# A change to a kernel

A Trainium2 kernel in raw Bass. Each change is traced through the code before it is run; then its result is given, and at the end why.

## The inputs

From the reference program:

~~~python
D_MODEL = 2048
BATCH = 1
SEQ = 256
DEPTH = 1
N_MIXERS = 2
N_HEADS = 16
HEAD_DIM = 128
N_KV_GROUPS = 4
HEADS_PER_GROUP = N_HEADS // N_KV_GROUPS
CMP_BLOCK = 32
CMP_STRIDE = 16
CMP_HIDDEN = 2 * HEAD_DIM
SEL_BLOCK = 64
SEL_TOPK = 16
WINDOW = 512
Q_BLOCK = 128
N_GATES = 3
KV_WIDTH = N_KV_GROUPS * HEAD_DIM
NSA_IN_COLS = N_HEADS * HEAD_DIM + 6 * KV_WIDTH + N_GATES * N_HEADS
REL_BUCKETS = 32
REL_MAX_DIST = 128
SSM_GROUP = 16
SSM_GROUPS = D_MODEL // SSM_GROUP
SSM_STATE = 64
D_FF = ((8 * D_MODEL + 2) // 3 + 255) // 256 * 256
N_NSA_LAYERS = (DEPTH + N_MIXERS - 1) // N_MIXERS
N_S5_LAYERS = DEPTH // N_MIXERS
RMS_EPS = 1e-6
NEG_INF = -1e30
FORCE_SCORE = 1e9
CHUNK = 64
MLSTM_HEADS = 8
MLSTM_WIDTH = D_MODEL
MLSTM_HEAD_DIM = MLSTM_WIDTH // MLSTM_HEADS
QK_CONV_WIDTH = 4
POOL_GROUPS = 4
POOL_WIDTH = D_MODEL // 2
POOL_GROUP_DIM = POOL_WIDTH // POOL_GROUPS
POOL_WINDOWS = (2, 4, 8, 16)
_drawn_inputs = setup_inputs
def setup_inputs(seed=0):
    out = dict(first_inputs(seed))
    for name, value in second_inputs(seed + 1).items():
        if name != "x":
            out[name + "_2"] = value
    return out
def setup_inputs(seed=0):
    import zlib
    import numpy as np
    out = dict(_drawn_inputs(seed))
    spreads = {}
    factors = {'mix_norm_g': 3.259,
     'cmp_pos_k': 7.917,
     'mlstm_i_bias_2': 64.0,
     'qk_conv_b_2': 8.0,
     'mlstm_norm_w_2': 3.088,
     'ffn_norm_g': 4.253,
     'cmp_pos_v': 2.715}
    for name, (base, spread) in spreads.items():
        noise = np.random.default_rng([zlib.crc32(name.encode()), seed]).standard_normal(out[name].shape)
        drawn = base * np.exp(spread * noise) if base else spread * noise
        out[name] = jnp.asarray(drawn.astype(out[name].dtype))
    for name, factor in factors.items():
        out[name] = (out[name] * factor).astype(out[name].dtype)
    return out
~~~

## The kernel

This version passes the check below. Parts that the changes do not touch are left out, as marked.

~~~python
import math
from contextlib import ExitStack, contextmanager
import numpy as np
import concourse.bass as bass
from concourse import mybir
F32 = mybir.dt.float32
F32R = mybir.dt.float32r
ACT = mybir.ActivationFunctionType
ALU = mybir.AluOpType
P = 128
S = 256
D = 2048
TT = S // P
KT = D // P
HEADS, GROUPS, DH = 16, 4, 128
HPG = HEADS // GROUPS
CB, CS = 32, 16
NC = (S - CB) // CS + 1
# ... lines 19 to 21 left out
CH = 2 * DH
MH, MD = 8, 256
# ... lines 24 to 27 left out
BLK, FT = 512, 4
HB, HT = BLK // 2, FT // 2
CC = 1024
NB = KT // 2
ND = FKT // 2
RING = 4
AHEAD = 3
NUP = FF // BLK
# ... lines 36 to 44 stand in the diff
C_ML = C_DOWN + 4 * ND
# ... lines 46 to 59 stand in the diff
O_SEL, O_CMP, O_WIN = 0, TRI, TRI + 32
PCOLS = O_WIN + TRI
Q_CONV, K_CONV, N_W, P_SC, P_W = 0, 20, 40, 44, 46
P_BAND = P_W + TT * PG
CUR = P_BAND + TT * S
MIX, FFN, FINAL, PRE, POST = range(5)
# ... lines 66 to 70 left out
class Pos:
    def __init__(self, base, i=0, n=0):
        if isinstance(i, int):
            base, i, n = base + i * n, 0, 0
        assert n % RING == 0
        self.base, self.i, self.n = base, i, n
    def at(self, j):
        return self.base + j if self.n == 0 else self.i * self.n + (self.base + j)
    def slot(self, j):
        return (self.base + j) % RING
    def lap(self, j):
        lap = (self.base + j) // RING
        return lap if self.n == 0 else self.i * (self.n // RING) + lap
    def exists(self, j):
        return self.n != 0 or self.base + j < CHUNKS
    def after_first_lap(self, j):
        return self.n != 0 or self.base + j >= RING
# ... lines 88 to 90 left out
    def link(self, instruction):
        self.k += 1
        instruction.then_inc(self.done, 1)
        base = self.start + self.k
        self.engine.wait_ge(self.done, base if isinstance(self.i, int) else self.i * self.per + base)
# ... lines 96 to 104 left out
def program(nc, d):
    ctx = ExitStack()
    def sb(name, shape, dt=F32, scope=ctx):
        return scope.enter_context(nc.sbuf_tensor(name, shape, dt))
    def sem(name):
        return ctx.enter_context(nc.semaphore(name))
    raw = [sb(f"raw{n}", [P, CC]) for n in range(RING)]
    w_hl = [sb(f"w_hl{n}", [P, 2, CC], F32R) for n in range(RING)]
    x_hl = sb("x_hl", [P, KT, 2, S], F32R)
# ... lines 114 to 120 left out
    cross = sb("cross", [P, HT, S])
    rms = sb("rms", [P, 5, S + TT])
    rtmp = sb("rtmp", [P, S + TT])
    with ExitStack() as s1:
        k_all = sb("k_all", [P, GROUPS, KC + 2 * S], scope=s1)
        v_sw = sb("v_sw", [P, 2, TT, GROUPS * DH], scope=s1)
        bias = sb("bias", [P, HEADS, S + TT * NC], scope=s1)
        gate = sb("gate", [P, HEADS, 3, TT], scope=s1)
        g_sig = sb("g_sig", [3 * HEADS, S], scope=s1)
        q_t = sb("q_t", [P, HPG, S], scope=s1)
# ... lines 131 to 137 left out
        hid_in = sb("hid_in", [GROUPS * NC, 2, CH], scope=s1)
        hid = sb("hid", [P, 2, 2, GROUPS * NC], scope=s1)
        with ExitStack() as s1a:
            ohd = sb("ohd", [BUCKETS + 1, 2 * S], scope=s1a)
            u_row = sb("u_row", [HEADS, 2 * S], scope=s1a)
# ... lines 143 to 150 stand in the diff
            prob_t = sb("prob_t", [P, 2, TRI], scope=s1c)
            prob_ct = sb("prob_ct", [NC, S], scope=s1c)
            bias_g = sb("bias_g", [P, HPG, S + TT * NC], scope=s1c)
            top = sb("top", [P, 3, TT], scope=s1c)
            ntop = sb("ntop", [P, 3, TT], scope=s1c)
# ... lines 156 to 165 stand in the diff
            cur = sb("cur", [P, CUR], scope=s3a)
            decay = sb("decay", [P, MH, TRI], scope=s3a)
            emm = sb("emm", [P, TT, MH], scope=s3a)
# ... lines 169 to 178 left out
            g_fm = rtmp[0:2 * MH, 0:S]
# ... lines 180 to 197 left out
    sets = [ctx.enter_context(nc.psum_tensor(f"set{n}", [P, 2 * BLK], F32)) for n in range(2)]
    m_01 = ctx.enter_context(nc.psum_tensor("misc01", [P, 2 * BLK], F32))
# ... lines 200 to 202 left out
    hi_ready, lo_ready = sem("hi_ready"), sem("lo_ready")
    chunks_done = sem("chunks_done")
    taken = sem("taken")
    crossed = sem("crossed")
# ... lines 207 to 215 left out
    blk_in_ready, blk_h_ready, blk_ready = sem("blk_in_ready"), sem("blk_h_ready"), sem("blk_ready")
    hid_ready, hid_done, hid_copied, kvc_sum, kvc_ready = sem("hid_ready"), sem("hid_done"), sem("hid_copied"), sem("kvc_sum"), sem("kvc_ready")
# ... lines 218 to 241 left out
    def sums(unit):
        both = sets[unit % 2][:, :].rearrange("p (f m s) -> p f m s", f=HT, m=2)
# ... lines 244 to 246 left out
    def rows(n, count=FT):
        return row(n).unsqueeze(1).to_broadcast([P, count, S])
    def col(n, t):
# ... lines 250 to 255 stand in the diff
            return Pos(C_ML), B_ML
        unit = B_ML + 1 + 2 * b
        return Pos(C_ML + 1 + b * NB, i, NML), (unit + 12 * i if isinstance(i, int) else i * 12 + unit)
    def ml_set(i, b):
        return (B_ML + (0 if isinstance(i, int) and i == 0 and b == 0 else 1)) % 2
    @block.sync
    def _(sp):
        def load(c, slot):
            sp.dma_start(raw[slot][:, :], d["weights"][c]).then_inc(raw_ready[slot], 16)
# ... lines 265 to 269 left out
        with sp.Fori(1, CHUNKS // RING) as i:
            for n in range(RING):
                sp.wait_ge(lo_ready, i * RING + (n - RING + 1))
                load(i * RING + n, n)
        for c in range(CHUNKS // RING * RING, CHUNKS):
            sp.wait_ge(lo_ready, c - RING + 1)
            load(c, c % RING)
        for n, ready, count in ((0, y_ready, 1), (1, y_ready, 2), (2, y2_ready, 1), (3, y_ready, 3)):
            sp.wait_ge(ready, count)
# ... lines 279 to 281 left out
    def _(pool):
        own = Chain(pool, pool_own)
# ... lines 284 to 294 left out
        pool.dma_start(bias[:, :, 0:S], bass.AP(tensor=u_dram.tensor, offset=0,
                                              ap=[[1, P], [2 * S, HEADS], [1, S]])).then_inc(bias_in, 16)
# ... lines 297 to 303 left out
        def group(gi, first=False, last_group=False):
            for n in range(HPG):
# ... lines 306 to 315 left out
                pr, sh = prob[n % 2], share[n % 2]
                for b, t, lo, w in ((1, 0, O_SEL, P), (1, 1, O_SEL + P, S), (0, 0, O_CMP, NC),
                                    (0, 1, O_CMP + 16, NC), (2, 0, O_WIN, P), (2, 1, O_WIN + P, S)):
# ... lines 319 to 325 stand in the diff
        with pool.Fori(1, GROUPS - 1) as gi:
            group(gi)
        group(GROUPS - 1, last_group=True)
        pool.wait_ge(chunks_done, C_ML)
# ... lines 330 to 332 left out
        pool.wait_ge(decay_ready, MH // 2)
# ... lines 334 to 340 left out
        part = y_t[:, 2 * FT:3 * FT, :]
        own.link(g.tensor_tensor(part, part, rows(POST), ALU.mult))
        g.tensor_tensor(part, part, h[:, 2 * FT:3 * FT, :], ALU.add).then_inc(y2_ready, 1)
    @block.scalar
    def _(act):
        own = Chain(act, act_own)
        a = nc.scalar.activation
        def split(at, j):
            if not at.exists(j):
                return
# ... lines 351 to 357 stand in the diff
                act.wait_ge(taken, unit)
            a(dst, src, ACT.Copy).then_inc(crossed, 1)
        def splits(at, count, extras=None, unit=None, the_set=0):
            for j in range(count):
                split(at, j + AHEAD)
                if unit is not None and j == count // 2:
                    take_cross(at.at(j), unit, sums(the_set)[1], cross[:, :, :])
                if extras and j in extras:
                    extras[j]()
            if unit is not None:
                take_cross(at.at(count), unit + 1, sums(the_set + 1)[1], cross[:, :, :])
        def operand(kt, n):
            gain = gain2[:, kt] if n is None else gains[:, n, kt]
            a(x_hl[:, kt, 0, :], h[:, kt, :], ACT.Copy, scale=gain).then_inc(xh_ready, 1)
# ... lines 372 to 380 left out
        for n in range(4):
# ... lines 382 to 386 left out
            for kt in range(4 * n, 4 * n + 4):
                operand(bass.ds(kt, 1), MIX)
        def square_x(n):
            square(x_sq[n], h[:, 4 * n:4 * n + 4, :], None).then_inc(sq_ready, 1)
        splits(Pos(C_KV), NB, {n: lambda n=n: square_x(n) for n in range(4)} | {7: lambda: root(MIX, 1)}, B_KV)
        splits(Pos(C_KV + NB), NB, None, B_KV + 2)
# ... lines 393 to 415 stand in the diff
            for b, t, lo, w in ((1, 0, O_SEL, P), (1, 1, O_SEL + P, S), (0, 0, O_CMP, NC),
                                (0, 1, O_CMP + 16, NC), (2, 0, O_WIN, P), (2, 1, O_WIN + P, S)):
                last = a(pr[:, lo:lo + w], pr[:, lo:lo + w], ACT.Exp, bias=ntop[:, b, t:t + 1],
                         accum_out=total[n % 2][:, b, t:t + 1])
            last.then_inc(exps_done, 1)
        def take_pt(gi, n):
# ... lines 422 to 427 left out
            a(prob_ct[:, P:S], m[3][0:NC, TRI:BLK], ACT.Copy).then_inc(pt_ready, 1)
        def attention(gi, slot):
            n = slot // 2
            if slot % 2 == 0:
                if real(gi, n - 2):
                    take_pt(gi, n - 2)
                if real(gi, n - 1):
# ... lines 435 to 441 stand in the diff
        def out_operand(n):
            for f in range(FT):
# ... lines 444 to 451 left out
        def up(i, first):
# ... lines 453 to 457 left out
            a(f_hl[:, bass.ds(i * FT, FT), 0, :], f_b[:, :, :], ACT.Copy).then_inc(fh_ready, 1)
# ... lines 459 to 473 left out
        def zg_sigmoid(i):
            act.wait_ge(taken, i * 12 + (B_ML + 13))
            a(t2[:, :, :], t1[:, :, :], ACT.Sigmoid).then_inc(zg_sig, 1)
        def ya_high(i):
            act.wait_ge(ya_made, i + 1)
            a(ya_hl[:, bass.ds(i * FT, FT), 0, :], hn, ACT.Copy).then_inc(yah_ready, 1)
        def mlstm(i, first):
# ... lines 481 to 483 left out
                root(PRE, 4)
            act.wait_ge(taken, ml_block(i, 0)[1] + 2)
# ... lines 486 to 492 stand in the diff
                a(g_t[:, 1, :, :], g_t[:, 1, :, :], ACT.Ln, bias=1.0).then_inc(g2_log, 1)
            def yb_high():
                act.wait_ge(yb_made, i + 1)
                a(yb_hl[:, bass.ds(i * 2, 2), 0, :], t2[:, 2:4, :], ACT.Copy).then_inc(ybh_ready, 1)
# ... lines 497 to 499 left out
            def decays(pair):
                act.wait_ge(decay_arg, 1)
                for k in (2 * pair, 2 * pair + 1):
                    for t in range(TT):
                        part = decay[:, k, t * P:(t + 1) * P + t * P]
# ... lines 505 to 513 left out
            def take_pmt(n):
                act.wait_ge(mpt_done, i * 2 + (n + 1))
                a(pm_t[:, :], m[1][:, 0:TRI], ACT.Copy).then_inc(mpt_ready, 1)
# ... lines 517 to 530 left out
        def merge(i, extras=None):
# ... lines 532 to 540 left out
            a(m_hl[:, bass.ds(i * FT, FT), 0, :], m_t[:, :, :], ACT.Copy).then_inc(mh2_ready, 1)
# ... lines 542 to 562 left out
    def _(dve):
        own = Chain(dve, dve_own)
        v = nc.vector
        tt, stt = v.tensor_tensor, v.scalar_tensor_tensor
        def split(at, j):
# ... lines 568 to 575 stand in the diff
                    urgent[j]()
                split(at, j + AHEAD)
                if half and j == count // 2:
                    dve.wait_ge(chunks_done, at.at(count // 2))
                    half()
                if extras and j in extras:
                    extras[j]()
            dve.wait_ge(chunks_done, at.at(count))
        def psum(number):
            return sets[number % 2][:, :].rearrange("p (f s) -> p f s", f=FT)
        def summed(dst, unit, the_set, no_cross):
            dve.wait_ge(crossed, unit + (1 - no_cross))
            return tt(dst, sums(the_set)[0], cross[:, :, :], ALU.add)
        def halves(dst):
            return [dst[:, h * HT:(h + 1) * HT, :] for h in range(2)]
        def operand(kt, n, count):
            gain = gain2[:, kt] if n is None else gains[:, n, kt]
            dve.wait_ge(xh_ready, count)
            stt(x_hl[:, kt, 1, :], h[:, kt, :], gain, x_hl[:, kt, 0, :].bitcast(F32),
                ALU.mult, ALU.subtract).then_inc(x_ready, 1)
        def variance(count, bank=0, width=S + TT):
            dve.wait_ge(stats_sum, count)
            own.link(v.tensor_scalar(rtmp[:, 0:width], m[bank][:, 0:width], 1.0 / D, EPS, ALU.mult, ALU.add))
            v.reciprocal(rtmp[:, 0:width], rtmp[:, 0:width]).then_inc(var_ready, 1)
# ... lines 600 to 621 left out
        def take(unit, the_set, no_cross, dst, norm, scale=None):
# ... lines 623 to 627 left out
        def take_block(at, unit, the_set, no_cross, dst, norm, scale=None, free=None, **steps):
            low, high = halves(dst)
            def take_low():
                if free:
                    dve.wait_ge(*free)
                take(unit, the_set, no_cross, low, norm, scale)
            splits(at, NB, half=take_low, **steps)
            take(unit + 1, the_set + 1, no_cross, high, norm, scale)
        def take_tokens(number, dsts, norm, width=BLK):
            for t in range(TT):
                last = v.tensor_scalar(dsts[t], sets[number % 2][:, t * width:t * width + dsts[t].shape[-1]],
                                       col(norm, t), None, ALU.mult)
            last.then_inc(taken, 1)
        def relative():
            dve.wait_ge(rel_done, 1)
            v.tensor_copy(u_row[:, :], m[3][0:HEADS, :]).then_inc(u_ready, 1)
        def first_half():
            dve.wait_ge(u_out, 16)
            summed(kv_c[:, 0, 0:HT, :], B_KV, B_KV, 0).then_inc(taken, 1)
# ... lines 647 to 649 left out
        splits(Pos(C_KV), NB, {1: relative, 2: lambda: add_x_squares(0, 1, 2), 4: lambda: add_x_squares(2, 3, 4),
                               5: all_x_squares, 7: lambda: variance(1)}, half=first_half)
        own.link(summed(kv_c[:, 0, HT:, :], B_KV + 1, B_KV + 1, 0))
        dve.wait_ge(rms_ready, 1)
        dve.wait_ge(taken, B_KV + 1)
        tt(kv_c[:, 0, :, :], kv_c[:, 0, :, :], rows(MIX), ALU.mult).then_inc(taken, 1)
        take_block(Pos(C_KV + NB), B_KV + 2, B_KV, 0, kv_c[:, 1, :, :], MIX)
        for n in range(2):
            def blk_input(n=n):
                dve.wait_ge(taken, B_KV + 2 * n + 2)
                if n == 0:
                    dve.wait_ge(small_in, 80)
                for half in range(2):
                    src = kv_c[:, n, :, :].rearrange("p g (c l) -> p l g c", l=CS)[:, :, :, half:half + NC]
                    tt(blk_in[:, half * CS:(half + 1) * CS, :, :], src,
                       pos[:, n, half * CS:(half + 1) * CS].unsqueeze(2).unsqueeze(3)
# ... lines 666 to 675 stand in the diff
                dst = k_all[:, half * HT:(half + 1) * HT, KC:].rearrange("p g (t n s) -> p g n t s", t=TT, n=2)[:, :, n, :, :]
                dve.wait_ge(crossed, unit + 1)
                own.link(tt(dst, sums(unit)[0].rearrange(split_in_two, t=TT),
                            cross[:, :, :].rearrange(split_in_two, t=TT), ALU.add))
# ... lines 680 to 691 stand in the diff
            for t in range(TT):
                last = v.tensor_copy(gate[:, :, :, t],
                                     m[0][:, t * 48:(t + 1) * 48].rearrange("p (b h) -> p h b", b=3))
            own.link(last)
# ... lines 696 to 705 stand in the diff
                          m[2][:, 0:4 * GROUPS * NC]).then_inc(hid_copied, 1)
        def compressed():
            dve.wait_ge(kvc_sum, 1)
            v.tensor_copy(k_all[:, :, 0:NC], m[0][:, 0:GROUPS * NC].rearrange("p (g c) -> p g c", g=GROUPS))
            v.tensor_copy(v_c[:, :, :].rearrange("p g d -> p (g d)"), m[1][0:NC, :]).then_inc(kvc_ready, 1)
        def mask_scores(gi, n):
# ... lines 712 to 723 left out
            whole = m_01[:, :].rearrange("p (t s) -> p t s", t=TT)
# ... lines 725 to 747 left out
        def take_head(gi, n):
            head = gi * HPG + n
            dve.wait_ge(o_done, head + 1)
            halves = "p (t s) -> p t s"
            src = m[1][:, 0:S].rearrange(halves, t=TT)[:, :, ::-1]
            high = o_hl[:, bass.ds(head, 1), 0, :].rearrange("p a (t s) -> p (a t) s", t=TT)
            low = o_hl[:, bass.ds(head, 1), 1, :].rearrange("p a (t s) -> p (a t) s", t=TT)
            own.link(v.tensor_copy(high, src))
            tt(low, src, high.bitcast(F32), ALU.subtract).then_inc(o_ready, 1)
        def heads_out(gi, slots=NB):
# ... lines 758 to 760 left out
                make_share(gi, n - 1)
            if real(gi, n):
                mask_scores(gi, n)
# ... lines 764 to 774 stand in the diff
            tt(h[:, kts, :], sums(number)[1], h[:, kts, :], ALU.add).then_inc(taken, 1)
        def out_operands(n, count):
            dve.wait_ge(taken, count)
            for f in range(FT):
                operand(bass.ds(n * FT + f, 1), FFN, n * FT + (KT + f + 1))
        def out_block(n):
            kts = bass.ds(n * FT, FT)
            tt(h[:, kts, :], psum(B_OUT + n), h[:, kts, :], ALU.add).then_inc(taken, 1)
            out_operands(n, B_OUT + n + 1)
        def first_out():
            dve.wait_ge(chunks_done, C_OUT + 14)
# ... lines 786 to 791 left out
        for n in (2, 3):
            unit = B_OUT + 2 * n - 2
            splits(Pos(C_OUT, n, NB), NB, {1: h_squares(n - 1)},
                   half=lambda n=n, unit=unit: add_to_h(unit, bass.ds(n * FT, HT)))
            add_to_h(unit + 1, bass.ds(n * FT + HT, HT))
            out_operands(n, unit + 2)
        def up(i, first):
            if first:
                splits(Pos(C_UP), NB, {1: h_squares(3), 4: lambda: variance(2)}, half=lambda: summed(
                    f_a[:, 0:HT, :], B_UP, B_UP, NO_CROSS_UP).then_inc(taken, 1))
# ... lines 802 to 814 left out
            kts = bass.ds(i * FT, FT)
            tt(f_hl[:, kts, 1, :], f_b[:, :, :], f_hl[:, kts, 0, :].bitcast(F32), ALU.subtract).then_inc(f_ready, 1)
# ... lines 817 to 821 left out
        for j in range(4):
            unit = B_DOWN + 2 * j
            splits(Pos(C_DOWN + j * ND), ND, final_squares(j - 1) if j else None,
                   half=lambda unit=unit, j=j: add_to_h(unit, bass.ds(j * FT, HT)))
            add_to_h(unit + 1, bass.ds(j * FT + HT, HT))
            dve.wait_ge(taken, unit + 2)
# ... lines 828 to 835 left out
        def zg_times_z(i):
            dve.wait_ge(taken, i * 12 + (B_ML + 13))
# ... lines 838 to 841 left out
        def ya_low(i):
            dve.wait_ge(yah_ready, i + 1)
            kts = bass.ds(i * FT, FT)
            tt(ya_hl[:, kts, 1, :], hn, ya_hl[:, kts, 0, :].bitcast(F32), ALU.subtract).then_inc(ya_ready, 1)
        def mlstm(i, first):
            at, number = ml_block(i, 0)
            the_set = ml_set(i, 0)
            def scale_tokens(dst):
                return [v.tensor_scalar(dst[:, t, :], dst[:, t, :], col(PRE, t), None, ALU.mult) for t in range(TT)][-1]
            if first:
                splits(at, NB, final_squares(3) | {6: lambda: variance(4), 7: second_variance}, half=lambda: summed(
                    t1[:, 0:2, :], number, the_set, NO_CROSS_ML).then_inc(taken, 1))
                own.link(summed(t1[:, 2:4, :], number + 1, the_set + 1, NO_CROSS_ML))
                dve.wait_ge(rms_ready, 4)
                own.link(tt(rms[:, PRE, :], rms[:, PRE, :], rms[:, FINAL, :], ALU.mult))
                scale_tokens(t1)
                tt(t1[:, 2:4, :], t1[:, 2:4, :], rows(PRE, 2), ALU.mult).then_inc(taken, 1)
# ... lines 859 to 864 stand in the diff
                    own.link(summed(t1[:, 0:2, :], number, the_set, NO_CROSS_ML))
                    scale_tokens(t1).then_inc(taken, 1)
                splits(at, NB, {0: lambda: zg_times_z(i - 1), 1: lambda: zg_times_sigmoid(i - 1), 3: lambda: ya_low(i - 1)},
                       half=take_u)
                take(number + 1, the_set + 1, NO_CROSS_ML, t1[:, 2:4, :], PRE)
# ... lines 870 to 879 left out
            def log_forget():
                dve.wait_ge(g2_log, 1)
                stt(g_t[:, 0, :, :], g_pre[:, :, MH:2 * MH], 0.0, g_t[:, 1, :, :], ALU.min, ALU.subtract).then_inc(g2_f, 1)
            def cumulated():
# ... lines 884 to 886 left out
                tt(g_t[:, 2, :, :], g_pre[:, :, 0:MH], sums, ALU.subtract).then_inc(g_ready, 1)
            def row_copy():
                dve.wait_ge(g_row_done, 1)
                v.tensor_copy(g_row, m[2][0:MH, 0:S]).then_inc(g_row_ready, 1)
            def arguments(pair):
                dve.wait_ge(g_bc_done, 1)
                for k in (2 * pair, 2 * pair + 1):
                    src = m[pair][:, (k % 2) * S:(k % 2) * S + S]
                    for t in range(TT):
                        part = slice(t * P, (t + 1) * P + t * P)
# ... lines 897 to 916 left out
            def yb_low():
                dve.wait_ge(ybh_ready, i + 1)
                kts = bass.ds(i * 2, 2)
                tt(yb_hl[:, kts, 1, :], t2[:, 2:4, :], yb_hl[:, kts, 0, :].bitcast(F32), ALU.subtract).then_inc(yb_ready, 1)
# ... lines 921 to 941 left out
            if first:
                extras = {0: z_silu, 1: gate_inputs, 2: take_pooled, 3: log_forget, 4: together(take_mixed, cumulated),
                          6: together(yb_low, row_copy)}
            else:
                extras = {0: z_silu, 2: take_pooled, 4: take_mixed, 6: yb_low}
# ... lines 947 to 1019 left out
        def merge(i, extras=None):
# ... lines 1021 to 1034 left out
            tt(m_t[:, :, :], m_a[:, :, :], m_b[:, :, :], ALU.add).then_inc(mg_made, 1)
            dve.wait_ge(mh2_ready, i + 1)
            kts = bass.ds(i * FT, FT)
            tt(m_hl[:, kts, 1, :], m_t[:, :, :], m_hl[:, kts, 0, :].bitcast(F32), ALU.subtract).then_inc(m_ready, 1)
# ... lines 1039 to 1041 left out
        def out_taken(n, half):
            kt = n * FT + half * HT
            unit = B_WO + 2 * n + half
            summed(out_t[:, kt:kt + HT, :], unit, unit, NO_CROSS_ML).then_inc(taken, 1)
        def first_layer_out(kt):
            stt(h[:, kt, :], h[:, kt, :], gains[:, FINAL, kt:kt + 1], row(FINAL), ALU.mult, ALU.mult)
        for n in range(4):
            splits(Pos(C_WO + n * NB), NB, {j: lambda kt=n * FT + j: first_layer_out(kt) for j in range(FT)} |
                   ({5: lambda n=n: add_squares(sq, 0, 16 + n, n == 1)} if n else {}),
                   half=lambda n=n: out_taken(n, 0))
            out_taken(n, 1)
        variance(5, width=S)
        dve.wait_ge(rms_ready, 5)
        for n in (0, 1, 3):
            dve.wait_ge(y_scaled, n + 1)
            part = y_t[:, n * FT:(n + 1) * FT, :]
            own.link(tt(part, part, rows(POST), ALU.mult))
            tt(part, part, h[:, n * FT:(n + 1) * FT, :], ALU.add).then_inc(y_ready, 1)
    @block.tensor
    def _(pe):
        mm = nc.tensor.matmul
        def await_set(number):
            if isinstance(number, int):
                if number > 1:
                    pe.wait_ge(taken, number - 1)
            else:
                pe.wait_ge(taken, number - 1)
        def block_features(at, j, out, hl, kts, first):
            pe.wait_ge(lo_ready, at.at(j) + 1)
# ... lines 1071 to 1080 left out
        def block_tokens(at, j, out, hl, kts, first):
            pe.wait_ge(lo_ready, at.at(j) + 1)
            w = w_hl[at.slot(j)]
            for k, kt in enumerate(kts):
                for t in range(TT):
                    o = out[:, t * BLK:(t + 1) * BLK]
                    c = slice(k * BLK, (k + 1) * BLK)
                    x = slice(t * P, (t + 1) * P)
                    mm(o, hl[:, kt, 0, x], w[:, 0, c], start=first and k == 0, stop=False, skip_group_check=True)
                    mm(o, hl[:, kt, 0, x], w[:, 1, c], start=False, stop=False, skip_group_check=True)
                    last = mm(o, hl[:, kt, 1, x], w[:, 0, c], start=False, stop=True, skip_group_check=True)
            return last
        def unit_features(at, j, out, hl, kts, first, low_first):
            w = w_hl[at.slot(j)]
            tiles = [(k, kt, f) for k, kt in enumerate(kts) for f in range(HT)]
            def high():
                for k, kt, f in tiles:
                    c = slice(k * HB + f * P, k * HB + (f + 1) * P)
                    last = mm(out[:, f * 2 * S:(f + 1) * 2 * S], w[:, 0, c], hl[:, kt, :, :], start=first and k == 0, stop=low_first,
                              skip_group_check=True)
                return last
            def low():
                pe.wait_ge(lo_ready, at.at(j) + 1)
# ... lines 1104 to 1113 left out
        def unit_tokens(at, j, out, hl, kts, first, low_first):
            w = w_hl[at.slot(j)]
            tiles = [(k, kt, t) for k, kt in enumerate(kts) for t in range(TT)]
            pe.wait_ge(lo_ready, at.at(j) + 1)
            def high():
# ... lines 1119 to 1122 left out
            def low():
# ... lines 1124 to 1130 left out
            high()
            return low()
        def chunk(at, j, wait, emit):
            pe.wait_ge(hi_ready, at.at(j) + 1)
# ... lines 1135 to 1159 stand in the diff
            return lambda kt: (x_ready, count + kt + 1)
        pe.wait_ge(ones_ready, 1)
        for _ in range(WARM_UP):
            mm(m[3][:, 0:P], ones[:, :], ones[:, :], start=True, stop=True)
        def relative():
            pe.wait_ge(small_in, 80)
            pe.wait_ge(consts, 1)
            mm(m[3][0:HEADS, :], rel[:, :], ohd[:, :], start=True, stop=True).then_inc(rel_done, 1)
        def stats(k, bank, count):
            pe.wait_ge(stats_ready, count)
            mm(m[bank][:, 0:S], ones[:, :], stat[:, k, :], start=True, stop=True)
            for t in range(TT):
                last = mm(m[bank][:, S + t:S + t + 1], stat[:, k, t * P:(t + 1) * P], ones[:, 0:1], start=True, stop=True)
            last.then_inc(stats_sum, 1)
# ... lines 1174 to 1206 stand in the diff
            pe.wait_ge(hid_ready, 2)
            for n in range(2):
                for f in range(2):
                    o = (n * 2 + f) * GROUPS * NC
# ... lines 1211 to 1213 left out
        def compressed():
# ... lines 1215 to 1222 left out
        def scores(gi, n):
            if n == 0:
                pe.wait_ge(taken, gi * 2 + (B_Q + 2))
# ... lines 1226 to 1234 left out
            mm(m[1][:, K1:K1 + P], q0, keys[:, KC + P:K1], start=True, stop=True).then_inc(scores_done, 1)
        def transposes(gi, n):
# ... lines 1237 to 1245 left out
            tr(m[3][0:NC, TRI:BLK], pr[:, O_CMP + 16:O_CMP + 16 + NC], ident[:, :]).then_inc(pt_done, 1)
        def values(gi, n):
# ... lines 1248 to 1257 left out
            mm(m[1][:, 0:S], v_cg[:, :], prob_ct[:, :], start=False, stop=True).then_inc(o_done, 1)
        def attention(gi, slot):
# ... lines 1260 to 1263 left out
            else:
                if real(gi, n - 2):
                    values(gi, n - 2)
                if real(gi, n - 1):
# ... lines 1268 to 1274 stand in the diff
        def heads_ready(kt):
            return (o_ready, kt + 1)
        await_set(B_OUT)
        at, slot = Pos(C_OUT), 0
        for block_no, j0, count in ((0, 0, 6), (1, 0, 6), (0, 6, 2), (1, 6, 2)):
            for j in range(j0, j0 + count):
                kts = (2 * j, 2 * j + 1)
                if (block_no, j) == (1, 0):
                    await_set(B_OUT + 1)
# ... lines 1284 to 1290 left out
        def up(i, first):
            gemm(Pos(C_UP, i, 2 * NB), i * 4 + B_UP, B_UP, ready=operand_ready(KT) if first else None,
                 steps={3: lambda: stats(0, 0, 5)} if first else None)
# ... lines 1294 to 1297 left out
        with pe.Fori(0, 2) as i:
            for b in range(2):
                gemm(Pos(C_DOWN + b * ND, i, 2 * ND), i * 4 + (B_DOWN + 2 * b), B_DOWN, n=ND, hl=f_hl,
                     ready=(lambda kt: (f_ready, kt // FT + 1)) if b == 0 else None)
        def mlstm(i, first):
            at, number = ml_block(i, 0)
            def norms():
                stats(0, 0, 13)
                stats(1, 1, 13)
            gemm(at, number, ml_set(i, 0), emit=(unit_tokens, unit_features),
# ... lines 1308 to 1314 stand in the diff
                    last = nc.tensor.transpose(m[3][:, t * 2 * MH:(t + 1) * 2 * MH], g_fm[:, t * P:(t + 1) * P],
                                               ident[0:2 * MH, 0:2 * MH])
                last.then_inc(gt_done, 1)
            def pooled():
                pe.wait_ge(taken, number + 1)
# ... lines 1320 to 1336 left out
            def forget_sums():
# ... lines 1338 to 1340 left out
                mm(m[3][:, MH:2 * MH], tri, g_t[:, 0, 1, :], start=False, stop=True).then_inc(f_done, 1)
# ... lines 1342 to 1353 left out
            gemm(ml_block(i, 1)[0], ml_block(i, 1)[1], ml_set(i, 1),
                 steps={1: pooled, 3: mixed} | ({0: gate_inputs, 4: forget_sums, 5: g_rows} if first else {}))
# ... lines 1356 to 1388 left out
            def head_squares(n):
# ... lines 1390 to 1392 left out
                mm(m[3][:, 0:S], ones[:, :], t2[:, 2 * n, :], start=True, stop=True).then_inc(mn_done, 1)
            gemm(ml_block(i, 4)[0], ml_block(i, 4)[1], ml_set(i, 4),
                 steps={1: lambda: head_scores(0), 3: lambda: head_transposes(0), 4: lambda: head_values(0),
                        5: lambda: head_scores(1), 7: lambda: head_transposes(1)})
            gemm(ml_block(i, 5)[0], ml_block(i, 5)[1], ml_set(i, 5),
                 steps={1: lambda: head_values(1), 2: lambda: head_squares(0), 5: lambda: head_squares(1)})
# ... lines 1399 to 1401 left out
        with pe.Fori(0, 4) as i:
            gemm(Pos(C_MG, i, NMG), i * 8 + B_MG, B_MG)
            gemm(Pos(C_MG + NB, i, NMG), i * 8 + (B_MG + 2), B_MG)
            gemm(Pos(C_MG + 2 * NB, i, NMG), i * 8 + (B_MG + 4), B_MG, hl=ya_hl,
                 ready=lambda kt: (ya_ready, kt // FT + 1))
            gemm(Pos(C_MG + 3 * NB, i, NMG), i * 8 + (B_MG + 6), B_MG, n=NB // 2, hl=yb_hl,
                 ready=lambda kt: (yb_ready, kt // 2 + 1))
        with pe.Fori(0, 2) as i:
            for b in range(2):
                gemm(Pos(C_WO + b * NB, i, 2 * NB), i * 4 + (B_WO + 2 * b), B_WO, hl=m_hl,
                     ready=(lambda kt: (m_ready, kt // FT + 1)) if b == 0 else None)
# ... lines 1413 to 1450 left out
def blocks(w):
    k, n = w.shape
    return w.reshape(k // (2 * P), 2, P, n // BLK, BLK).transpose(3, 0, 2, 1, 4).reshape(n // BLK, k // (2 * P), P, CC)
def halves(w):
    k, n = w.shape
    return w.reshape(k // (4 * P), 4, P, n // BLK, 2, HB).transpose(3, 4, 0, 2, 1, 5).reshape(n // BLK, k // (2 * P), P, CC)
def lay_out(a):
    def vec(x):
        return x.reshape(-1, P).T
    w_in = a["nsa_w_in"][0]
# ... lines 1461 to 1474 stand in the diff
    up = a["ffn_w_in"][0]
    gate_part, value_part = halves(up[:, :FF]), halves(up[:, FF:])
    for j in range(NUP):
        stream += [gate_part[j], value_part[j]]
    stream += list(halves(a["ffn_w_out"][0]))
    w2 = a["w_in_2"][0]
    at = 0
    cols = {}
    for name, width in (("q", D), ("k", D), ("v", D), ("o", D), ("z", D), ("gates", 2 * MH), ("u", len(POOLS) * PG),
                        ("zb", len(POOLS) * PG), ("ga", D), ("gb", D)):
# ... lines 1485 to 1506 left out
    ], axis=2)
# ... lines 1508 to 1529 left out
~~~

## The check

Each version is built for the chip and then run in the instruction-level simulator with its race detector on. The run must end, and the outputs must be finite and agree with the reference within bounds. A version can fail by a data race, a semaphore race, a deadlock, NaN or inf, wrong values, a read of memory that it has not written, or a refusal by the build. The simulator fills memory that was never written with NaN and refuses most reads of bytes that still belong to an earlier tile. The race detector takes semaphore waits and drains, with what follows from them, as order. Queue order serves between TensorE's matmuls and transposes, except in the row-tile case below; on another engine it does not order a compute instruction's write after an earlier compute instruction's read, whatever the distance. It also counts as data races, when nothing orders them, two engines on one PSUM bank and 32-partition quadrant, reads included; two matmuls from different row tiles of one tiling mode into one bank and quadrant; and two Pool instructions in which different Q7 cores both read or both write the same 16 partitions, the cores being counted from each operand's start partition. A wait on an engine's compute instruction covers its earlier compute instructions. Most reads of SBUF or PSUM bytes last written under another tensor's name are refused, padding included.

## Change 1, to the kernel above

~~~diff
--- before.py
+++ after.py
@@ -36,9 +36,9 @@
 NML = 6 * NB
 NMG = 3 * NB + NB // 2
 C_KV = 0
-C_G1 = C_KV + 6 * NB
-C_CMP = C_G1 + 1
-C_Q = C_CMP + 2 * NB
+C_G1 = C_KV + 4 * NB
+C_VC = C_G1 + 1
+C_Q = C_VC + 4 * NB
 C_OUT = C_Q + 4 * NB
 C_UP = C_OUT + 4 * NB
 C_DOWN = C_UP + 2 * NUP * NB
@@ -46,14 +46,16 @@
 C_MG = C_ML + 1 + 4 * NML
 C_WO = C_MG + 4 * NMG
 CHUNKS = C_WO + 4 * NB
-B_KV, B_G1, B_CMP, B_Q = 0, 10, 11, 13
+NARROW = (C_G1, C_ML + NB)
+B_KV, B_G1, B_VC, B_Q = 0, 8, 9, 13
 B_OUT = B_Q + 2 * GROUPS
 B_UP = B_OUT + 6
 B_DOWN = B_UP + 4 * NUP
 B_ML = B_DOWN + 8
 B_MG = B_ML + 1 + 4 * 12
 B_WO = B_MG + 4 * 8
-NO_CROSS_G1, NO_CROSS_UP, NO_CROSS_ML = 2, 8, 16
+NO_CROSS_Q, NO_CROSS_UP, NO_CROSS_ML = 2, 8, 16
+LOW = 64
 TRI = P + S
 KC = 16
 K1 = KC + S
@@ -143,8 +145,7 @@
         with ExitStack() as s1b:
             kv_c = sb("kv_c", [P, 2, GROUPS, S], scope=s1b)
             blk_in = sb("blk_in", [P, CB, GROUPS, NC], scope=s1b)
-            blk_hi = sb("blk_hi", [P, 2, CB, GROUPS * NC], F32R, scope=s1b)
-            blk_lo = sb("blk_lo", [P, 2, CB, GROUPS * NC], F32R, scope=s1b)
+            blk_hl = sb("blk_hl", [P, 2, CB, LOW + GROUPS * NC], F32R, scope=s1b)
         with ExitStack() as s1c:
             o_hl = sb("o_hl", [P, HEADS, 2, S], F32R, scope=s1c)
             prob = [sb(f"prob{n}", [P, PCOLS], scope=s1c) for n in range(2)]
@@ -156,10 +157,12 @@
             total = [sb(f"total{n}", [P, 3, TT], scope=s1c) for n in range(2)]
             share = [sb(f"share{n}", [P, 3, TT], scope=s1c) for n in range(2)]
     with ExitStack() as s2:
+        f_lead = sb("f_lead", [P, 8], scope=s2)
         f_hl = sb("f_hl", [P, FKT, 2, S], F32R, scope=s2)
         f_a = sb("f_a", [P, FT, S], scope=s2)
         f_b = sb("f_b", [P, FT, S], scope=s2)
     with ExitStack() as s3:
+        ya_lead = sb("ya_lead", [P, 8], scope=s3)
         ya_hl = sb("ya_hl", [P, KT, 2, S], F32R, scope=s3)
         yb_hl = sb("yb_hl", [P, 2 * len(POOLS), 2, S], F32R, scope=s3)
         with ExitStack() as s3a:
@@ -250,6 +253,12 @@
         return rms[:, n, S + t:S + t + 1]
     def flat(ap):
         return ap.rearrange("p a b -> p (a b)")
+    def parts(at, j):
+        w, whole = w_hl[at.slot(j)], raw[at.slot(j)][:, :]
+        if at.n == 0 and at.at(j) in NARROW:
+            both = w[:, :, :].rearrange("p a c -> p (a c)").rearrange("p (k a c) -> p k a c", k=KT, a=2)
+            return both[:, :, 0, :], both[:, :, 1, :], whole.rearrange("p (k c) -> p k c", k=KT)
+        return w[:, 0, :], w[:, 1, :], whole
     block = ctx.enter_context(nc.Block())
     def ml_block(i, b):
         if isinstance(i, int) and i == 0 and b == 0:
@@ -319,7 +328,7 @@
                     last = g.tensor_tensor(pr[:, lo:lo + w], pr[:, lo:lo + w],
                                            sh[:, b, t:t + 1].to_broadcast([P, w]), ALU.mult)
                 last.then_inc(probs_ready, 1)
-        pool.wait_ge(taken, B_G1)
+        pool.wait_ge(taken, B_Q)
         pool.wait_ge(kvc_ready, 1)
         load_bias(0)
         group(0, first=True)
@@ -351,7 +360,8 @@
             act.wait_ge(raw_ready[at.slot(j)], (at.lap(j) + 1) * 16)
             if at.after_first_lap(j):
                 act.wait_ge(chunks_done, at.at(j) - (RING - 1))
-            a(w_hl[at.slot(j)][:, 0, :], raw[at.slot(j)][:, :], ACT.Copy).then_inc(hi_ready, 1)
+            high, _, whole = parts(at, j)
+            a(high, whole, ACT.Copy).then_inc(hi_ready, 1)
         def take_cross(done, unit, src, dst):
             act.wait_ge(chunks_done, done)
             if not isinstance(unit, int) or unit > 0:
@@ -393,23 +403,21 @@
         for n in range(2):
             def blk_high(n=n):
                 act.wait_ge(blk_in_ready, 2 * n + 2)
-                a(blk_hi[:, n, :, :].rearrange("p l c -> p (l c)"),
-                  blk_in[:, :, :, :].rearrange("p l g c -> p (l g c)"), ACT.Copy).then_inc(blk_h_ready, 1)
+                a(blk_hl[:, n, :, 0:GROUPS * NC], blk_in[:, :, :, :].rearrange("p l g c -> p l (g c)"),
+                  ACT.Copy).then_inc(blk_h_ready, 1)
             splits(Pos(C_KV + 2 * NB, n, NB), NB, {2: blk_high}, B_KV + 4 + 2 * n)
-        for n in range(2):
-            splits(Pos(C_KV + 4 * NB, n, NB), NB)
         def gate_sigmoid():
             act.wait_ge(taken, B_G1 + 1)
             a(g_sig[:, :], g_sig[:, :], ACT.Sigmoid).then_inc(gates_sig, 1)
+        def hidden_gelu(n):
+            act.wait_ge(taken, B_VC + 2 * n + 2)
+            a(hid_in[:, n, :], hid_in[:, n, :], ACT.Gelu_apprx_tanh).then_inc(hid_ready, 1)
         splits(Pos(C_G1), 1)
-        take_cross(C_G1 + 1, B_G1, sets[B_G1 % 2][0:3 * HEADS, S:2 * S], cross[0:3 * HEADS, 0, :])
-        gate_sigmoid()
+        take_cross(C_G1 + 1, B_G1, sets[B_G1 % 2][LOW:LOW + 3 * HEADS, 0:S], cross[0:3 * HEADS, 0, :])
         for n in range(2):
-            splits(Pos(C_CMP + n * NB), NB)
-            take_cross(C_CMP + (n + 1) * NB, B_CMP + n, sets[(B_CMP + n) % 2][0:GROUPS * NC, CH:2 * CH],
+            splits(Pos(C_VC + 2 * n * NB), 2 * NB, {2: lambda: hidden_gelu(0)} if n else {1: gate_sigmoid})
+            take_cross(C_VC + 2 * (n + 1) * NB, B_VC + 2 * n, m[3 - n][LOW:LOW + GROUPS * NC, 0:CH],
                        cross[0:GROUPS * NC, 0, :])
-            act.wait_ge(taken, B_CMP + n + 1)
-            a(hid_in[:, n, :], hid_in[:, n, :], ACT.Gelu_apprx_tanh).then_inc(hid_ready, 1)
         def exps(gi, n):
             act.wait_ge(masked, gi * HPG + (n + 1))
             pr = prob[n % 2]
@@ -435,7 +443,7 @@
                     exps(gi, n - 1)
         def attentions(gi, slots=NB):
             return {s: lambda s=s: attention(gi, s) for s in range(slots)}
-        splits(Pos(C_Q), NB, None, B_Q, B_Q)
+        splits(Pos(C_Q), NB, {0: lambda: hidden_gelu(1)}, B_Q, B_Q)
         splits(Pos(C_Q + NB), NB, attentions(0), B_Q + 2, B_Q)
         with act.Fori(1, GROUPS - 1) as gi:
             splits(Pos(C_Q + NB, gi, NB), NB, attentions(gi), gi * 2 + (B_Q + 2), B_Q)
@@ -486,7 +494,7 @@
             a(t2[:, 0:2, :], t1[:, 2:4, :], ACT.Sigmoid).then_inc(z_sig, 1)
             if first:
                 splits(Pos(C_ML + NB), 1)
-                take_cross(C_ML + NB + 1, B_ML + 2, sets[(B_ML + 2) % 2][0:2 * MH, S:2 * S], cross[0:2 * MH, 0, :])
+                take_cross(C_ML + NB + 1, B_ML + 2, sets[(B_ML + 2) % 2][LOW:LOW + 2 * MH, 0:S], cross[0:2 * MH, 0, :])
             def softplus():
                 act.wait_ge(g2_pre, 1)
                 own.link(a(g_t[:, 1, :, :], g_t[:, 0, :, :], ACT.Exp))
@@ -568,8 +576,8 @@
             if not at.exists(j):
                 return
             dve.wait_ge(hi_ready, at.at(j) + 1)
-            s = at.slot(j)
-            tt(w_hl[s][:, 1, :], raw[s][:, :], w_hl[s][:, 0, :].bitcast(F32), ALU.subtract).then_inc(lo_ready, 1)
+            high, low, whole = parts(at, j)
+            tt(low, whole, high.bitcast(F32), ALU.subtract).then_inc(lo_ready, 1)
         def splits(at, count, extras=None, urgent=None, half=None):
             for j in range(count):
                 if urgent and j in urgent:
@@ -666,10 +674,8 @@
                        .to_broadcast([P, CS, GROUPS, NC]), ALU.add).then_inc(blk_in_ready, 1)
             def blk_low(n=n):
                 dve.wait_ge(blk_h_ready, n + 1)
-                tt(blk_lo[:, n, :, :].rearrange("p l c -> p (l c)"),
-                   blk_in[:, :, :, :].rearrange("p l g c -> p (l g c)"),
-                   blk_hi[:, n, :, :].rearrange("p l c -> p (l c)").bitcast(F32),
-                   ALU.subtract).then_inc(blk_ready, 1)
+                tt(blk_hl[:, n, :, LOW:], blk_in[:, :, :, :].rearrange("p l g c -> p l (g c)"),
+                   blk_hl[:, n, :, 0:GROUPS * NC].bitcast(F32), ALU.subtract).then_inc(blk_ready, 1)
             def take_keys(half, n=n):
                 unit = B_KV + 4 + 2 * n + half
                 split_in_two = "p g (t s) -> p g t s"
@@ -680,12 +686,11 @@
                 tt(dst, dst, rows(MIX, HT).rearrange(split_in_two, t=TT), ALU.mult).then_inc(taken, 1)
             splits(Pos(C_KV + (2 + n) * NB), NB, {1: blk_input, 3: blk_low}, half=lambda: take_keys(0))
             take_keys(1)
-        for n in range(2):
-            splits(Pos(C_KV + (4 + n) * NB), NB)
-            take_tokens(B_KV + 8 + n, [v_sw[:, n, t, :] for t in range(TT)], MIX)
+        v.memset(blk_hl[:, :, :, GROUPS * NC:LOW].bitcast(F32), 0.0)
         splits(Pos(C_G1), 1)
-        dve.wait_ge(crossed, B_G1 + 1 - NO_CROSS_G1)
+        dve.wait_ge(crossed, B_G1 + 1)
         own.link(tt(g_sig[:, ::-1], sets[B_G1 % 2][0:3 * HEADS, 0:S], cross[0:3 * HEADS, 0, :], ALU.add))
+        own.link(tt(g_sig[:, ::-1], sets[B_G1 % 2][0:3 * HEADS, S:2 * S], g_sig[:, ::-1], ALU.add))
         tt(g_sig[:, ::-1], g_sig[:, ::-1], rms[0:3 * HEADS, MIX, 0:S], ALU.mult).then_inc(taken, 1)
         def gates_out():
             dve.wait_ge(gates_done, 1)
@@ -696,10 +701,11 @@
             tt(gate[:, :, 0, :], gate[:, :, 0, :], valid[:, :].unsqueeze(1).to_broadcast([P, HEADS, TT]),
                ALU.mult).then_inc(gates_ready, 1)
         for n in range(2):
-            splits(Pos(C_CMP + n * NB), NB, {5: gates_out} if n == 0 else None)
-            dve.wait_ge(crossed, B_CMP + n + 1 - NO_CROSS_G1)
-            tt(hid_in[:, n, :], sets[(B_CMP + n) % 2][0:GROUPS * NC, 0:CH], cross[0:GROUPS * NC, 0, :],
-               ALU.add).then_inc(taken, 1)
+            splits(Pos(C_VC + 2 * n * NB), 2 * NB, None if n else {8: gates_out})
+            take_tokens(B_VC + n, [v_sw[:, n, t, :] for t in range(TT)], MIX)
+            dve.wait_ge(crossed, B_G1 + 2 + n)
+            own.link(tt(hid_in[:, n, :], m[3 - n][0:GROUPS * NC, 0:CH], cross[0:GROUPS * NC, 0, :], ALU.add))
+            tt(hid_in[:, n, :], m[3 - n][0:GROUPS * NC, CH:2 * CH], hid_in[:, n, :], ALU.add).then_inc(taken, 1)
         def hidden():
             dve.wait_ge(hid_done, 1)
             v.tensor_copy(hid[:, :, :, :].rearrange("p n f c -> p (n f c)"),
@@ -764,11 +770,11 @@
         def softmaxes(gi, slots=NB):
             return {2 * n + 1: lambda n=n: softmax_step(gi, n) for n in range(slots // 2)}
         q_scale = DH ** -0.5
-        take_block(Pos(C_Q), B_Q, B_Q, NO_CROSS_G1, q_t[:, :, ::-1], MIX, q_scale, extras={3: hidden, 5: compressed})
-        take_block(Pos(C_Q + NB), B_Q + 2, B_Q, NO_CROSS_G1, q_t[:, :, ::-1], MIX, q_scale,
+        take_block(Pos(C_Q), B_Q, B_Q, NO_CROSS_Q, q_t[:, :, ::-1], MIX, q_scale, extras={3: hidden, 5: compressed})
+        take_block(Pos(C_Q + NB), B_Q + 2, B_Q, NO_CROSS_Q, q_t[:, :, ::-1], MIX, q_scale,
                    extras=heads_out(0), urgent=softmaxes(0))
         with own.loop(1, GROUPS - 1, 4 * HPG + 2) as gi:
-            take_block(Pos(C_Q + NB, gi, NB), gi * 2 + (B_Q + 2), B_Q, NO_CROSS_G1, q_t[:, :, ::-1], MIX, q_scale,
+            take_block(Pos(C_Q + NB, gi, NB), gi * 2 + (B_Q + 2), B_Q, NO_CROSS_Q, q_t[:, :, ::-1], MIX, q_scale,
                        extras=heads_out(gi), urgent=softmaxes(gi))
         def add_to_h(number, kts):
             own.link(tt(h[:, kts, :], sums(number)[0], h[:, kts, :], ALU.add))
@@ -859,6 +865,7 @@
                 splits(Pos(C_ML + NB), 1)
                 dve.wait_ge(crossed, B_ML + 3 - NO_CROSS_ML)
                 own.link(tt(g_fm[:, :], sets[(B_ML + 2) % 2][0:2 * MH, 0:S], cross[0:2 * MH, 0, :], ALU.add))
+                own.link(tt(g_fm[:, :], sets[(B_ML + 2) % 2][0:2 * MH, S:2 * S], g_fm[:, :], ALU.add))
                 tt(g_fm[:, :], g_fm[:, :], rms[0:2 * MH, PRE, 0:S], ALU.mult).then_inc(taken, 1)
             else:
                 def take_u():
@@ -1135,25 +1142,27 @@
             if wait:
                 pe.wait_ge(*wait)
             emit().then_inc(chunks_done, 1)
-        def unit(at, j0, number, the_set, n, ready, hl, emit, steps):
-            await_set(number)
+        def unit(at, j0, number, the_set, n, ready, hl, emit, steps, first_wait=None):
+            if first_wait is not None:
+                pe.wait_ge(taken, first_wait)
+            else:
+                await_set(number)
             for j in range(n):
                 kts = range(4 * j, 4 * j + 4)
                 chunk(at, j0 + j, ready(kts[-1]) if ready else None,
                       lambda: emit(at, j0 + j, sets[the_set % 2], hl, kts, j == 0, j % 2 == 1))
                 if steps and j0 + j in steps:
                     steps[j0 + j]()
-        def gemm(at, number, the_set, n=NB, ready=None, hl=x_hl, emit=(unit_features, unit_features), steps=None):
+        def gemm(at, number, the_set, n=NB, ready=None, hl=x_hl, emit=(unit_features, unit_features), steps=None,
+                 first_wait=None):
             for half in range(2):
                 unit(at, half * (n // 2), number + half, the_set + half, n // 2, ready if half == 0 else None, hl,
-                     emit[half], steps)
-        def narrow(at, out, width):
+                     emit[half], steps, first_wait if half == 0 else None)
+        def narrow(at, out):
             pe.wait_ge(lo_ready, at.at(0) + 1)
-            w = w_hl[at.slot(0)]
+            w = w_hl[at.slot(0)][:, :, :].rearrange("p a c -> p (a c)")
             for kt in range(KT):
-                c = slice(kt * width, (kt + 1) * width)
-                mm(out[0:width, 0:2 * S], w[:, 0, c], x_hl[:, kt, :, :], start=kt == 0, stop=False, skip_group_check=True)
-                last = mm(out[0:width, S:2 * S], w[:, 1, c], x_hl[:, kt, 0, :], start=False, stop=kt == KT - 1,
+                last = mm(out[:, 0:2 * S], w[:, kt * 2 * LOW:(kt + 1) * 2 * LOW], x_hl[:, kt, :, :], start=kt == 0, stop=kt == KT - 1,
                           skip_group_check=True)
             last.then_inc(chunks_done, 1)
         def operand_ready(count):
@@ -1174,33 +1183,28 @@
         for n in range(4):
             gemm(Pos(C_KV + n * NB), B_KV + 2 * n, B_KV, ready=operand_ready(0) if n == 0 else None,
                  steps={1: relative, 6: lambda: stats(0, 0, 1)} if n == 0 else None)
-        for n in range(2):
-            await_set(B_KV + 8 + n)
-            at = Pos(C_KV + (4 + n) * NB)
-            for j in range(NB):
-                chunk(at, j, None, lambda: block_tokens(at, j, sets[(B_KV + n) % 2], x_hl, (2 * j, 2 * j + 1), j == 0))
         await_set(B_G1)
-        narrow(Pos(C_G1), sets[B_G1 % 2], 3 * HEADS)
+        narrow(Pos(C_G1), sets[B_G1 % 2])
         def gates():
             pe.wait_ge(gates_sig, 1)
             for t in range(TT):
                 last = nc.tensor.transpose(m[0][:, t * 48:(t + 1) * 48], g_sig[:, (1 - t) * P:(2 - t) * P],
                                            ident[0:3 * HEADS, 0:3 * HEADS])
             last.then_inc(gates_done, 1)
+        def compression(at, j, out, n, kts):
+            pe.wait_ge(lo_ready, at.at(j) + 1)
+            w = w_hl[at.slot(j)]
+            for k, kt in enumerate(kts):
+                last = mm(out, blk_hl[:, n, kt, :], w[:, :, k * CH:(k + 1) * CH], start=kt == 0, stop=kt == CB - 1,
+                          skip_group_check=True)
+            last.then_inc(chunks_done, 1)
         for n in range(2):
-            await_set(B_CMP + n)
-            out = sets[(B_CMP + n) % 2][0:GROUPS * NC, 0:2 * CH]
-            at = Pos(C_CMP + n * NB)
+            pe.wait_ge(taken, B_G1 + n)
+            at = Pos(C_VC + 2 * n * NB)
             pe.wait_ge(blk_ready, n + 1)
             for j in range(NB):
-                pe.wait_ge(lo_ready, at.at(j) + 1)
-                w = w_hl[at.slot(j)]
-                for k in range(4):
-                    kt, c = 4 * j + k, slice(k * CH, (k + 1) * CH)
-                    mm(out, blk_hi[:, n, kt, :], w[:, :, c], start=kt == 0, stop=False, skip_group_check=True)
-                    last = mm(out[:, CH:2 * CH], blk_lo[:, n, kt, :], w[:, 0, c], start=False, stop=kt == CB - 1,
-                              skip_group_check=True)
-                last.then_inc(chunks_done, 1)
+                chunk(at, 2 * j, None, lambda: block_tokens(at, 2 * j, sets[(B_VC + n) % 2], x_hl, (2 * j, 2 * j + 1), j == 0))
+                compression(at, 2 * j + 1, m[3 - n][0:LOW + GROUPS * NC, :], n, range(4 * j, 4 * j + 4))
                 if n == 0 and j == 3:
                     gates()
         def hidden():
@@ -1268,7 +1272,7 @@
                     transposes(gi, n - 1)
         def attentions(gi, slots=NB):
             return {s: lambda s=s: attention(gi, s) for s in range(slots)}
-        gemm(Pos(C_Q), B_Q, B_Q, steps={2: hidden, 4: compressed})
+        gemm(Pos(C_Q), B_Q, B_Q, steps={2: hidden, 4: compressed}, first_wait=B_VC + 1)
         gemm(Pos(C_Q + NB), B_Q + 2, B_Q, steps=attentions(0))
         with pe.Fori(1, GROUPS - 1) as gi:
             gemm(Pos(C_Q + NB, gi, NB), gi * 2 + (B_Q + 2), B_Q, steps=attentions(gi))
@@ -1308,7 +1312,7 @@
                  ready=operand_ready(2 * KT) if first else None, steps={5: norms} if first else None)
             if first:
                 await_set(B_ML + 2)
-                narrow(Pos(C_ML + NB), sets[(B_ML + 2) % 2], 2 * MH)
+                narrow(Pos(C_ML + NB), sets[(B_ML + 2) % 2])
             def gate_inputs():
                 pe.wait_ge(taken, B_ML + 3)
                 for t in range(TT):
@@ -1461,14 +1465,15 @@
     kvw = HEADS * DH
     k_width = GROUPS * DH
     part = [w_in[:, kvw + n * k_width:kvw + (n + 1) * k_width] for n in range(6)]
-    stream = [halves(part[n])[0] for n in (0, 1, 2, 4)] + [blocks(part[n])[0] for n in (3, 5)]
+    stream = [halves(part[n])[0] for n in (0, 1, 2, 4)]
     def gate_chunk(w):
-        out = np.zeros((1, P, CC), np.float32)
-        out[0, :, :KT * w.shape[1]] = w.reshape(KT, P, w.shape[1]).transpose(1, 0, 2).reshape(P, -1)
-        return out
+        out = np.zeros((1, P, KT, LOW), np.float32)
+        out[0, :, :, :w.shape[1]] = w.reshape(KT, P, w.shape[1]).transpose(1, 0, 2)
+        return out.reshape(1, P, CC)
     stream.append(gate_chunk(w_in[:, kvw + 6 * k_width:]))
-    for name in ("cmp_w1_k", "cmp_w1_v"):
-        stream.append(a[name][0].reshape(NB, 4, P, CH).transpose(0, 2, 1, 3).reshape(NB, P, CC))
+    for n, name in ((3, "cmp_w1_k"), (5, "cmp_w1_v")):
+        compress = a[name][0].reshape(NB, 4, P, CH).transpose(0, 2, 1, 3).reshape(NB, P, CC)
+        stream.append(np.stack([blocks(part[n])[0], compress], axis=1).reshape(2 * NB, P, CC))
     stream += list(halves(w_in[:, :kvw]))
     o = blocks(a["nsa_w_out"][0][:, :2 * BLK])
     stream += [o[0][:6], o[1][:6], o[0][6:], o[1][6:], *halves(a["nsa_w_out"][0][:, 2 * BLK:])]
~~~

### Trace

**Step 1. The hunks in order.**
- Constants: C_G1 = 32, C_VC = 33, C_Q = 33 + 32 = 65 (as before); B_G1 = 8, B_VC = 9, B_Q = 13; NARROW and LOW = 64 are new.
- SBUF: blk_hi and blk_lo become blk_hl [P,2,32,124]; f_lead and ya_lead are added.
- parts(): interleaved high/low views of w_hl for narrow chunks, used by both split functions.
- Pool: its first wait on taken becomes taken ≥ 13.
- ACT: blk_high target, V splits removed, gate crossing from partitions 64:112, gate_sigmoid and hidden_gelu moved into extras, hidden crossings from m[3-n].
- DVE: blk_low target, a new memset of columns 60:64, three-part sums for G1, hidden and ML gates, V takes interleaved, NO_CROSS_Q.
- PE: first_wait, narrow with 128 columns, V and compression interleaved over sets and m[3], m[2].
- lay_out: gate chunk padded to 64 columns, V and compression chunks interleaved.

**Step 2. Do the chunk positions agree?** `np.stack([blocks(part[n])[0], compress], axis=1)` has shape [8,2,P,CC], so even offsets are V and odd are compression. PE takes `2 * j` and `2 * j + 1`. The stream holds 32 + 1 + 32 = 65 chunks before Q, which is C_Q.

**Step 3. Narrow layout.** KT * LOW = 16 * 64 = 1024 = CC, and the interleaved slot is 16 * 2 * 64 = 2048 floats. Chunk 32 is split from Pos(24) at j = 5, where at.n is 0, so `at.at(j) in NARROW` holds. The ML gate chunk C_ML+8 is split from Pos(C_ML) at j = 5, also static. The matmul gives rows 0:64 high weight and rows 64:128 low weight, against x high | x low. The sum takes [0:48, 0:S], [64:112, 0:S] and [0:48, S:2S], the three wanted products. Output is 512 fp32, one bank.

**Step 4. Semaphore counts.** K/V units give taken = 8 and crossed = 8. G1 gives taken 9 and crossed 9, matching `dve.wait_ge(crossed, B_G1 + 1)`. Then V0 is 10, hidden0 is 11, V1 is 12, hidden1 is 13; crossings are 10 and 11, matching `B_G1 + 2 + n`. Q unit 13 waits 13 + 1 - 2 = 12, the next crossing. The cross buffer is rewritten after taken ≥ 9 and ≥ 11, both after its last reader.

**Step 5. PSUM reuse.** V0 uses sets[1], last taken by unit 7, and PE waits taken ≥ 8. V1 uses sets[0] after taken ≥ 9, which covers G1. Q uses sets[1] after `first_wait=B_VC + 1` = 10, which covers V0; its second half awaits 13. In m[3], the old reader is the u_row copy, before taken 1. Hidden reads of m[3] and m[2] go ACT first, then DVE through crossed, so the two do not meet in one bank and quadrant. PE's hidden step waits hid_ready ≥ 2, which follows taken 13.

**Step 6. Could the moved extras deadlock?** gates_out sits at DVE j = 8 of Pos(33), after splitting chunk 44. That split needs chunks_done 41, which is chunk 40, j = 3 on PE. The gates transposes follow it and wait only for gates_sig. ACT gives that at its j = 1 once taken is 9, and DVE gives taken 9 once chunk 32 and crossing 9 are done. The circle does not close. hidden_gelu(0) waits taken 11 after ACT has supplied crossing 10; hidden_gelu(1) waits 13 after crossing 11.

**Step 7. Who writes blk_hl's 124 columns before PE reads them?** ACT writes 0:60 and DVE writes 64:124, covered by `pe.wait_ge(blk_ready, n + 1)`. Columns 60:64 come only from `v.memset(blk_hl[:, :, :, GROUPS * NC:LOW].bitcast(F32), 0.0)`. It carries no increment. It stands after both blk_low steps, so blk_ready has already reached 2 and says nothing of it.

**Step 8. Does another wait of PE cover the memset?** DVE's order around it:
- splits(Pos(24), 8): j = 6 splits chunk 33 (lo_ready 34), j = 7 splits 24 + 7 + 3 = 34 (lo_ready 35).
- waits chunks_done 32, then `take_keys(1)` brings taken to 8.
- memset.
- `splits(Pos(C_G1), 1)` splits chunk 35 (lo_ready 36).

So the first increment that covers the memset is lo_ready 36, and the next taken is 9.

PE's order:
- await_set(8): taken ≥ 7; narrow: lo_ready ≥ 33.
- n = 0: `pe.wait_ge(taken, B_G1 + n)` is taken ≥ 8, then blk_ready ≥ 1.
- V chunk 33: hi_ready ≥ 34, lo_ready ≥ 34.
- compression of chunk 34: lo_ready ≥ 34 + 1 = 35, then `mm(out, blk_hl[:, n, kt, :], ...)` for kt 0 to 3, reading all 124 columns.

Every threshold is met by an increment before the memset. Chunk 35 waits hi_ready and lo_ready ≥ 36, one chunk too late for kt 0 to 3.

**Step 9. Could ACT carry the order indirectly?** hi_ready 34 comes from ACT's split of chunk 33 in Pos(24) at j = 6, which waits raw_ready and chunks_done 30. Chunk 34's high needs chunks_done 31. Neither follows the memset. The crossing of G1 waits taken ≥ 8, again before it. The SP loads for those chunks wait on lower lo_ready values. No path exists. The page "DVE: scalar operands" gives DVE one in-order queue, but that orders DVE alone; the Trainium skill's overview says engines synchronise only through semaphores.

**Step 10. What does the unordered pair do?** The memset writes and a matmul reads columns 60:64 of blk_hl for n = 0, kt 0 to 3. In time the memset likely lands first, since PE has 16 narrow matmuls and a V chunk between. On a chip, were it late, what those columns hold would reach only output rows 60:64, which nobody reads. The detector counts waits, not elapsed time, so the pair stands as a write and a read with no order.

**Step 11. Remaining places.** For n = 1 the reads come after lo_ready well above 36. Pool's bias_g and prob writes come after taken 13, hence after chunk 64, so blk_hl is free. blk_hl has 7936 floats against 7680 in the two old tensors, 1 KiB more; the full space total cannot be formed. The stationary operand has 124 columns, within 128. Reads start at partition 0 or 64. Whether the builder accepts an F32 memset into an F32R matmul operand is not stated by the Trainium skill; a small risk of refusal remains.

**Step 12. Weighing.** Counts, banks, layout and arithmetic agree. The one fault is the memset of the pad columns, ordered only by lo_ready 36 while its first reader waits for 35. It does not depend on the schedule. The forecast is a data race in SBUF on blk_hl between DVE's memset and PE's first compression matmuls.

Verdict before the run: it fails with a data race (chance of passing: 11 in 100).

### Result

The version failed with a data race.

~~~text
RaceCondition: Single-core race (core 0)
READ(blk_hl) without proper synchronization with prior op WRITE(blk_hl) which is DVE instruction #83, but this READ is only synchronized with DVE instructions through #82.
Prior Instruction I-2882 : DVE Memset out=[dt.float32@blk_hl_set+60:[[7936, 128], [124, 64], [1, 4]]] mode=Const constant=0 
Current Instruction I-6089 :  PE Matmult wait:S[lo_ready]>=35 out=[dt.float32@misc3_set:[[512, 124], [1, 512]]] in=[dt.float32r@w_hl2_set:[[2048, 128], [1024, 2], [1, 256]], dt.float32r@blk_hl_set:[[7936, 128], [1, 124]]] start_tensor_calc=True stop_tensor_calc=False tile_size=(128, 128) tile_position=(0, 0) 
~~~

## Trying a fix

Step 8 found this: DVE instruction #83 is the memset of `blk_hl` columns 60:64, and PE's first compression matmul, waiting for lo_ready 35, is ordered only through #82. The repair must put the memset before an increment PE awaits; `blk_input` precedes `blk_ready`.

~~~diff
--- before.py
+++ after.py
@@ -668,4 +668,5 @@
                 if n == 0:
                     dve.wait_ge(small_in, 80)
+                    v.memset(blk_hl[:, :, :, GROUPS * NC:LOW].bitcast(F32), 0.0)
                 for half in range(2):
                     src = kv_c[:, n, :, :].rearrange("p g (c l) -> p l g c", l=CS)[:, :, :, half:half + NC]
@@ -687,5 +688,4 @@
             splits(Pos(C_KV + (2 + n) * NB), NB, {1: blk_input, 3: blk_low}, half=lambda: take_keys(0))
             take_keys(1)
-        v.memset(blk_hl[:, :, :, GROUPS * NC:LOW].bitcast(F32), 0.0)
         splits(Pos(C_G1), 1)
         dve.wait_ge(crossed, B_G1 + 1)
~~~

The memset now precedes both `blk_in_ready` increments of n = 0, so ACT's `blk_high` follows it, and `blk_ready` 1, which PE awaits, covers it. The columns stay disjoint from both other writers, and no count or allocation changes. The remaining risk is a left-out view on those bytes at the earlier point, or a later fault that this race hid; both seem less likely than a pass. Chance of passing: 77 in 100.

The patched version passed the check.

The run confirms that the patched version builds, ends, agrees with the reference and has no race left that the detector sees, in the simulator only; it was not run on a chip. The patch cures the fault with an order that the program already had: `blk_ready` now comes after the fill. Nothing of the change is given up, and the printed code shows no second fill of padding to mend.

## Why change 1 failed

The rule comes from the check: waits are order, and a wait on an engine's compute instruction covers that engine's earlier compute instructions, not its later ones. Before the change no columns lay between the parts: `blk_hi` and `blk_lo` were each written whole ahead of the `blk_ready` increment. A chip would lose no result (not run): columns 60:64 reach only output rows 60:64, while the sums read rows 0:60 and 64:124.

The trace in hindsight. The forecast was right. Step 8 decided it, and step 9 closed the indirect paths; the message and the patched version's pass bear both out. The failing run already shows that the build took the F32 memset on the F32R tensor, which settles the doubt in step 11. The pass also supports the counts, banks and stream order of steps 2 to 6, in the simulator only. Step 10's "likely lands first" was an estimate, which no run on a chip tested.

To carry over. When a change adds a write without its own increment, such as a fill of padding, find the later increments on that engine's compute instructions or drains and see whether each reader on another engine waits for one of them, directly or through another engine's wait. An operand's ready semaphore does not cover a fill issued after its increments.
